# A change to a kernel

A Trainium2 kernel in Tile. Each change is traced through the code before it is run; then its result is given, and at the end why.

## The inputs

From the reference program:

~~~python
D_MODEL = 1024
BATCH = 1
SEQ = 256
DEPTH = 1
DEC_BATCH = 1
DEC_SEQ = 1024
PAST_LEN = 128
MIX_WIDTH = D_MODEL
MLA_WIDTH = MIX_WIDTH // 2
NA_WIDTH = MIX_WIDTH - MLA_WIDTH
MLA_HEADS = 8
MLA_V_DIM = MLA_WIDTH // MLA_HEADS
MLA_NOPE_DIM = 64
MLA_ROPE_DIM = 32
MLA_QK_DIM = MLA_NOPE_DIM + MLA_ROPE_DIM
Q_LORA_RANK = 384
KV_LORA_RANK = 256
ROPE_THETA = 10000.0
Q_BLOCK = 128
NA_HEADS = 8
NA_HEAD_DIM = NA_WIDTH // NA_HEADS
GRID_W = 64
NA_KH = 8
NA_KW = 16
IN_COLS = Q_LORA_RANK + KV_LORA_RANK + MLA_ROPE_DIM + 3 * NA_WIDTH
D_FF = int(math.ceil(8 * D_MODEL / 3 / 256)) * 256
EPS = 1e-6
NEG_INF = -1e30
kernel_name = "hymba_mla_natten_encoder"
_drawn_inputs = setup_inputs
def setup_inputs(seed: int = 0) -> dict:
    key = jax.random.key(seed)
    ks = jax.random.split(key, 20)
    f32 = jnp.float32
    def w(k, shape, fan_in):
        return jax.random.normal(k, shape, f32) * (fan_in ** -0.5)
    def gain(k, shape):
        return 1.0 + 0.05 * jax.random.normal(k, shape, f32)
    L = DEPTH
    return {
        "x_prompt": jax.random.normal(ks[0], (BATCH, SEQ, D_MODEL), f32),
        "x_sample": jax.random.normal(ks[1], (DEC_BATCH, DEC_SEQ, D_MODEL), f32),
        "attn_norm_g": gain(ks[2], (L, D_MODEL)),
        "w_in": w(ks[3], (L, D_MODEL, IN_COLS), D_MODEL),
        "q_norm_g": gain(ks[4], (L, Q_LORA_RANK)),
        "kv_norm_g": gain(ks[5], (L, KV_LORA_RANK)),
        "w_uq": w(ks[6], (L, Q_LORA_RANK, MLA_HEADS * MLA_QK_DIM), Q_LORA_RANK),
        "w_ukv": w(ks[7], (L, KV_LORA_RANK, MLA_HEADS * (MLA_NOPE_DIM + MLA_V_DIM)), KV_LORA_RANK),
        "na_rpb": 0.1 * jax.random.normal(ks[8], (L, NA_HEADS, 2 * NA_KH - 1, 2 * NA_KW - 1), f32),
        "mla_out_g": gain(ks[9], (L, MLA_WIDTH)),
        "na_out_g": gain(ks[10], (L, NA_WIDTH)),
        "w_o": w(ks[11], (L, MIX_WIDTH, D_MODEL), MIX_WIDTH),
        "ffn_norm_g": gain(ks[12], (L, D_MODEL)),
        "w_gate": w(ks[13], (L, D_MODEL, D_FF), D_MODEL),
        "w_up": w(ks[14], (L, D_MODEL, D_FF), D_MODEL),
        "w_down": w(ks[15], (L, D_FF, D_MODEL), D_FF),
        "final_norm_g": gain(ks[16], (D_MODEL,)),
    }
def setup_inputs(seed=0):
    import zlib
    import numpy as np
    out = dict(_drawn_inputs(seed))
    spreads = {}
    factors = {}
    for name, (base, spread) in spreads.items():
        noise = np.random.default_rng([zlib.crc32(name.encode()), seed]).standard_normal(out[name].shape)
        drawn = base * np.exp(spread * noise) if base else spread * noise
        out[name] = __import__('jax').numpy.asarray(drawn.astype(out[name].dtype))
    for name, factor in factors.items():
        out[name] = (out[name] * factor).astype(out[name].dtype)
    return out
~~~

## The kernel

This version passes the check below. Parts that the changes do not touch are left out, as marked.

~~~python
import math
from contextlib import ExitStack
import numpy as np
import concourse.bass as bass
import concourse.tile as tile
from concourse import mybir
from concourse.masks import make_identity
from concourse._compat import with_exitstack
F32 = mybir.dt.float32
F32R = mybir.dt.float32r
AF = mybir.ActivationFunctionType
ALU = mybir.AluOpType
AX = mybir.AxisListType
PSUM = bass.MemoryType.PSUM
P = 128
D = 1024
NTOK_P, NTOK_S = 256, 1024
NTOK = NTOK_P + NTOK_S
NT = NTOK // P
KC = D // P
QR, KVR, RD = 384, 256, 32
CW = QR + KVR + RD
HEADS = 8
PAIRS = HEADS // 2
DH = 64
DFF = 2816
NF = DFF // P
# ... lines 28 to 31 left out
CHUNKS = ((0, 256), (256, 512), (768, 512))
@with_exitstack
def encoder_trunk(ctx: ExitStack, tc: tile.TileContext, x_tm, g_attn, w_c, w_v, w_qk,
                  g_q, g_kv, w_qn, w_qr, w_k, w_uv, rpb_s, rpb_p, g_mix, w_o, g_ffn,
                  w_gate, w_up, w_down, g_fin, cos_k, sin_k, m_int, m_edge,
                  m_prompt, y):
    nc = tc.nc
    cT_d = tc.dram_tile([2, 5, P, NTOK], F32R, name="cT_d")
    kr_d = tc.dram_tile([2, RD, NTOK], F32R, name="kr_d")
# ... lines 41 to 46 stand in the diff
            kw["side"] = side
        if space:
            kw["space"] = space
        return tc.alloc_tile_pool(name=name, bufs=bufs, **kw)
    def load(out, in_):
        nc.sync.dma_start(out=out, in_=in_)
    def store(out, in_):
        nc.scalar.dma_start(out=out, in_=in_)
    def store_r(out, in_):
        nc.scalar.dma_start(out=out.bitcast(F32), in_=in_.bitcast(F32))
    def load_r(out, in_):
        nc.sync.dma_start(out=out.bitcast(F32), in_=in_.bitcast(F32))
    const = pool("const")
    ctx.enter_context(tc.manual_schedule(engines={mybir.EngineType.SP}))
    ident = const.tile([P, P], F32, name="ident")
    make_identity(nc, ident)
    mhalf = const.tile([P, 2], F32, name="mhalf")
    nc.vector.memset(mhalf, -0.5)
    def rstd_of(out, ss, n):
        w = out.shape[1]
        nc.gpsimd.tensor_scalar(out=out, in0=ss, scalar1=1.0 / n, scalar2=EPS,
                                op0=ALU.mult, op1=ALU.add)
        nc.gpsimd.tensor_tensor(out=out, in0=out, in1=mhalf[:, 0:w], op=ALU.pow)
    def split_w(hi, lo, raw):
        nc.gpsimd.tensor_scalar(out=hi, in0=raw, scalar1=1.0, scalar2=1.0, op0=ALU.mult,
                                op1=ALU.mult)
        nc.gpsimd.tensor_tensor(out=lo, in0=raw, in1=hi, op=ALU.subtract)
    def split_ps(hi, lo, ps):
        nc.scalar.copy(out=hi, in_=ps)
        nc.vector.tensor_sub(out=lo, in0=ps, in1=hi)
    def split_ps_scaled(hi, lo, ps, s):
        nc.scalar.activation(hi, ps, AF.Copy, scale=s)
        nc.vector.scalar_tensor_tensor(out=lo, in0=ps, scalar=s, in1=hi,
                                       op0=ALU.mult, op1=ALU.subtract)
    def mm3(out, sh, sl, mh, ml, first, last):
        nc.tensor.matmul(out, lhsT=sh, rhs=mh, start=first, stop=False)
        nc.tensor.matmul(out, lhsT=sh, rhs=ml, start=False, stop=False)
        nc.tensor.matmul(out, lhsT=sl, rhs=mh, start=False, stop=last)
# ... lines 85 to 98 left out
    wc = []
    def load_wc(kc):
        raw = rx.tile([P, CW], F32, name="wc_raw", bufs=2)
# ... lines 102 to 104 left out
        nc.scalar.copy(out=h, in_=raw)
        nc.vector.tensor_sub(out=l, in0=raw, in1=h)
        wc.append((h, l))
    def norm_tile(t):
# ... lines 109 to 111 left out
        ss = ra.tile([P, 1], F32, name="ssx", bufs=2)
        nc.scalar.activation(h, x, AF.Square, accum_out=ss)
# ... lines 114 to 117 left out
        for q in range(2):
            tr = px.tile([P, 4, P], F32, name="trh", bufs=2)
# ... lines 120 to 122 left out
            sl = (slice(None), slice(4 * q, 4 * q + 4), slice(t * P, (t + 1) * P))
            split_ps(hT_h[sl], hT_l[sl], tr)
    def latents(t):
        ts_ = slice(t * P, (t + 1) * P)
        pq = pa.tile([P, QR], F32, name="lat", bufs=3)
        pk = pa.tile([P, QR], F32, name="lat", bufs=3)[:, 0:KVR + RD]
        for kc in range(KC):
            wh, wl = wc[kc]
# ... lines 131 to 133 left out
        ss = ra.tile([P, 2], F32, name="ssc", bufs=2)
        r = ra.tile([P, 2], F32, name="rc", bufs=2)
# ... lines 136 to 138 left out
        t2 = ra.tile([P, RD], F32, name="kr_t", bufs=2)
        nc.scalar.copy(out=c[:, 0:QR], in_=pq)
# ... lines 141 to 171 left out
    def load_wr():
        for c in range(3):
            raw = rx.tile([P, CW], F32, name="wc_raw", bufs=2)[:, 0:256]
            load(raw, w_qr[:, c])
            split_w(wr[:, 0, c], wr[:, 1, c], raw)
    def rope_q(t, stg):
        ts_ = slice(t * P, (t + 1) * P)
# ... lines 179 to 181 left out
        pv = pr.rearrange("p (h d) -> p h d", d=RD)
        t1 = ra.tile([P, HEADS, RD], F32, name="qr1", bufs=2)
        t2 = ra.tile([P, HEADS, RD], F32, name="qr2", bufs=2)
# ... lines 185 to 192 left out
        tr = pa.tile([P, 4, P], F32, name="trr")
# ... lines 194 to 200 left out
    for kc in range(KC):
# ... lines 202 to 221 left out
    def qk_weights(i):
        raw = rb.tile([P, KC, P], F32, name="wqk_raw")
        load(raw, w_qk[i])
        wh = rb.tile([P, KC, P], F32R, name="wqk_h", bufs=2)
        wl = rb.tile([P, KC, P], F32R, name="wqk_l", bufs=2)
        split_w(wh, wl, raw)
        wqk[i] = wh, wl
    def qk_ftile(i):
        wh, wl = wqk[i]
        dst = rq if (i // 2) % 2 == 0 else rc
        nm = "qk"[i % 2]
        ab = [dst.tile([P, NTOK], F32R, name=f"{nm}{x}") for x in "ab"]
        kl = dst.tile([P, NTOK], F32R, name="kl") if nm == "k" else None
        for c0, cn in CHUNKS:
            o = pj.tile([P, 512], F32, name="pj", bufs=2)[:, 0:cn]
            sl = slice(c0, c0 + cn)
# ... lines 238 to 254 left out
    ra.release()
    pa.release()
    pb = pool("pb", space=PSUM)
    rV = pool("rV", side="right")
    V = rV.tile([P, NT, 512], F32, name="V")
    rv = pool("rv", side="right")
    wv = []
    for kc in range(KC):
        raw = rv.tile([P, 512], F32, name="wv_raw", bufs=6)
        load(raw, w_v[kc])
        h = rv.tile([P, 512], F32R, name=f"wv_h{kc}")
        l = rv.tile([P, 512], F32R, name=f"wv_l{kc}")
        nc.scalar.copy(out=h, in_=raw)
        nc.vector.tensor_sub(out=l, in0=raw, in1=h)
        wv.append((h, l))
    for t in range(NT):
        ts_ = slice(t * P, (t + 1) * P)
        pv = pb.tile([P, 512], F32, name="na_t", bufs=2)
        for kc in range(KC):
            mm3(pv, hT_h[:, kc, ts_], hT_l[:, kc, ts_], wv[kc][0], wv[kc][1],
                kc == 0, kc == KC - 1)
        nc.scalar.copy(out=V[:, t], in_=pv)
    rv.release()
# ... lines 278 to 290 stand in the diff
            src = bass.AP(rpb_s.tensor, off, [[ls - 1, 8], [31, 32], [1, 24]])
            load(g[8 * qr:8 * qr + 8].rearrange("p r h j -> p (r h) j"), src)
        bs = rc.tile([P, 2, 2, 384], F32, name="b_s")
        for hh in range(2):
            gv = g[:, :, hh, :].rearrange("p r (g j) -> p g r j", j=8)
            for e in range(2):
                for gg in range(3):
                    nc.gpsimd.tensor_tensor(
                        out=bs[:, hh, e, gg * P:(gg + 1) * P].rearrange("p (r j) -> p r j", j=8),
                        in0=gv[:, gg],
# ... lines 301 to 307 stand in the diff
                off = rpb_p.offset + p * 7 * 254 + (3 - qr) * 254 + 63 - 32 * T
                src = bass.AP(rpb_p.tensor, off, [[lp - 1, 32], [127, 8], [1, 64]])
                load(gp[32 * qr:32 * qr + 32, T].rearrange("p r h c -> p (r h) c"), src)
            for hh in range(2):
                for u in range(2):
                    us = slice(u * P, (u + 1) * P)
                    nc.gpsimd.tensor_tensor(
                        out=bp[:, T, hh, us].rearrange("p (r c) -> p r c", r=4),
                        in0=gp[:, T, :, hh, 32 * u:32 * u + 32],
                        in1=mp_s[:, T, us].rearrange("p (r c) -> p r c", r=4), op=ALU.add)
        return bs, bp
    def na_pair(p, bs, bp):
        (qa, qb, _), (ka, kb, kl) = qk[2 * p], qk[2 * p + 1]
        units = [("s", j) for j in range(8)] + [("p", j) for j in range(2)]
        for kind, j in units:
            if kind == "s":
                qt = 2 + j
                j0, j1 = max(j - 1, 0), min(j + 1, 7)
                kts = list(range(2 + j0, 3 + j1))
# ... lines 327 to 331 left out
            l = rc.tile([P, 2], F32, name="na_l", bufs=3)
            nm = rc.tile([P, 2], F32, name="na_m", bufs=3)
            o = pb.tile([P, 2, DH], F32, name="na_o", bufs=2)
            for hh in range(2):
                hs = slice(64 * hh, 64 * hh + 64)
# ... lines 337 to 343 left out
                elif j == 0:
                    bias = bs[:, hh, 1, P:3 * P]
                elif j == 7:
# ... lines 347 to 349 left out
                sb = rc.tile([P, 384], F32, name="na_sb", bufs=4)[:, 0:n]
                nc.vector.tensor_tensor_reduce(out=sb, in0=s, in1=bias, scale=-1.0, scalar=3e38,
                                               op0=ALU.add, op1=ALU.min,
                                               accum_out=nm[:, hh:hh + 1])
                nc.scalar.activation(sb, sb, AF.Exp, scale=-1.0, bias=nm[:, hh:hh + 1],
                                     accum_out=l[:, hh:hh + 1])
                tp = pb.tile([P, 384], F32, name="na_t", bufs=2)[:, 0:n]
                for i in range(len(kts)):
                    nc.tensor.transpose(tp[:, i * P:(i + 1) * P], sb[:, i * P:(i + 1) * P], ident)
                pt = rc.tile([P, 384], F32, name="na_pt", bufs=3)[:, 0:n]
                if hh == 0:
                    nc.scalar.copy(out=pt, in_=tp)
                else:
                    nc.vector.tensor_copy(out=pt, in_=tp)
                h = 2 * p + hh
                for i, kt in enumerate(kts):
                    nc.tensor.matmul(o[:, hh], lhsT=pt[:, i * P:(i + 1) * P],
                                     rhs=V[:, kt, h * DH:(h + 1) * DH],
# ... lines 368 to 374 stand in the diff
        bias = na_bias(p)
        na_pair(p, *bias)
        if p + 1 < PAIRS:
            for i in range(2):
                qk_weights(2 * p + 2 + i)
# ... lines 380 to 414 stand in the diff
        load(rv_, src)
# ... lines 416 to 456 stand in the diff
        a, n = CHUNKS[ch]
        load_r(x[r0:r0 + 32],
               rope_d[p // 2, :, hrow:hrow + 32, a:a + n].rearrange("s p t -> p s t"))
        return x
    def k_tile(p, i, ch):
        x = kp_slot[i] if ch == 0 else k_slot[p % 2][i]
        r0 = 64 - 32 * i
        a, n = ((0, 256), (256, 1024))[ch]
        if p < 2 and (ch == 1 or p == 0):
            load_r(x[r0:r0 + 32], kr_d[:, :, a:a + n].rearrange("s p t -> p s t"))
            if i == 1:
                nc.gpsimd.memset(x[0:32].bitcast(F32), 0.0)
        return x
# ... lines 470 to 483 stand in the diff
            for x, ps in zip(K[i], (pP, pS)):
                split_ps(x[rs, 0], x[rs, 1], ps[rs])
        pP, pS = project(wq, 0, 3, (0, 1))
        for i in range(2):
            put_q(Q[i][0], i, pP)
            put_q(Q[i][1], i, pS[:, 0:512])
        return Q, K, wq
    def project_rest(p, Q, wq):
        for i in range(2):
            Q[i].append(q_tile(p, i, 2))
        _, pS = project(wq, 0, 3, (2,))
        for i in range(2):
            put_q(Q[i][2], i, pS[:, 512:])
    def attend(p, Q, K, c_lo, c_hi, sample):
        ntok = NTOK_S if sample else NTOK_P
        base = NTOK_P if sample else 0
# ... lines 500 to 503 left out
        for c in range(c_lo, c_hi):
            at = p2.tile([P, 2, P], F32, name="at", bufs=2)
            for i in range(2):
                rows = slice(0, 96 if i == 0 else 128)
                q = Q[i][1 + c // 2] if sample else Q[i][0]
                k = K[i][1] if sample else K[i][0]
                q0 = (c % 2) * 256
                l = p2.tile([P, 2], F32, name="ml", bufs=3)
                nm = p2.tile([P, 2], F32, name="mm", bufs=3)
# ... lines 513 to 518 left out
                for u in range(2):
                    us = slice(u * P, (u + 1) * P)
                    qs = slice(q0 + u * P, q0 + (u + 1) * P)
                    S = s_tile()[:, 0:ntok]
# ... lines 523 to 527 left out
                    nc.scalar.activation(ex, S, AF.Exp, bias=nm[:, u:u + 1], scale=1.0,
                                         accum_out=l[:, u:u + 1])
                    for g in range(ngrp):
                        tp = pp.tile([P, 4, P], F32, name="tp", bufs=2)[:, 0:gk]
                        for j in range(gk):
                            kt = g * gk + j
                            nc.tensor.transpose(tp[:, j], ex[:, kt * P:(kt + 1) * P], ident)
                        split_ps(pt[0][g][:, :, us], pt[1][g][:, :, us], tp)
                oT = pp.tile([P, 512], F32, name="o", bufs=2)[:, 0:256]
                for kt in range(nkt):
                    vv = vt[base // P + kt][:, 2 * p + i].rearrange("p s d -> p (s d)")
# ... lines 539 to 543 left out
                os_ = p2.tile([P, 256], F32, name="os", bufs=2)
                nc.scalar.copy(out=os_, in_=oT)
                op = pp.tile([P, 512], F32, name="o", bufs=2)[:, 0:256]
                for u in range(2):
                    us = slice(u * P, (u + 1) * P)
                    nc.tensor.transpose(op[:, us], os_[:, us], ident)
                ob = p2.tile([P, 2, 2, DH], F32, name="ob", bufs=2)
                nc.scalar.copy(out=ob.rearrange("p u s d -> p (u s d)"), in_=op)
                r = p2.tile([P, 2], F32, name="mr", bufs=3)
                nc.vector.reciprocal(r, l)
                nc.gpsimd.tensor_tensor(out=ob[:, :, 0], in0=ob[:, :, 0], in1=ob[:, :, 1],
                                        op=ALU.add)
                nc.gpsimd.tensor_tensor(out=at[:, :, i * DH:(i + 1) * DH], in0=ob[:, :, 0],
                                        in1=r.unsqueeze(2).to_broadcast([P, 2, DH]),
# ... lines 558 to 629 stand in the diff
        rstd_of(r, ss, 512)
        for i in range(2):
# ... lines 632 to 736 stand in the diff
    s = np.arange(NTOK_S).reshape(16, 8, 8).transpose(1, 0, 2).reshape(-1)
    return p, s
def _constants():
    po, so = _order()
    inv = (np.float32(10000.0) ** (-np.arange(0, RD, 2, dtype=np.float32) / np.float32(RD))).astype(np.float32)
    pos = np.concatenate([po, so]).astype(np.float32)
    ang = pos[:, None] * inv[None, :]
    c, s = np.cos(ang).astype(np.float32), np.sin(ang).astype(np.float32)
    c2 = np.concatenate([c, c], axis=1)
    s2 = np.concatenate([-s, s], axis=1)
    out = {
        "cos_k": c2.reshape(NT, P, RD).transpose(1, 0, 2),
        "sin_k": s2.reshape(NT, P, RD).transpose(1, 0, 2),
    }
    r, i = np.arange(16), np.arange(8)
    qr, qi = [v.reshape(P, 1, 1, 1) for v in np.meshgrid(r, i, indexing="ij")]
    gg, kr, kj = np.arange(3).reshape(1, 3, 1, 1), r.reshape(1, 1, 16, 1), i.reshape(1, 1, 1, 8)
# ... lines 754 to 757 left out
    out["m_int"] = np.where(rows & cols, 0.0, NEG).reshape(P, 384)
    out["m_edge"] = np.where(rows, 0.0, NEG).reshape(P, 384)
    qc = (np.arange(2).reshape(2, 1, 1) * 32 + (np.arange(P) % 32).reshape(1, P, 1))
    kc = ((np.arange(256) // P) * 32 + np.arange(256) % 32).reshape(1, 1, 256)
    cs = np.clip(qc - 8, 0, 48)
    out["m_prompt"] = np.where((kc >= cs) & (kc < cs + 16), 0.0, NEG).transpose(1, 0, 2)
    return {k: np.ascontiguousarray(v, dtype=np.float32) for k, v in out.items()}
def _layout(inp):
    a = {k: np.asarray(v) for k, v in inp.items()}
    po, so = _order()
    w_in = a["w_in"][0]
    o3 = CW
    w_nat = w_in[:, o3:].reshape(D, 3, HEADS * DH)
    f = {}
    f["x_tm"] = np.concatenate([a["x_prompt"][0][po], a["x_sample"][0][so]], axis=0)
    f["g_attn"] = a["attn_norm_g"][0]
    f["w_c"] = w_in[:, :CW].reshape(KC, P, CW)
    f["w_v"] = w_nat[:, 2].reshape(KC, P, 512)
    f["w_qk"] = w_nat[:, 0:2].reshape(KC, P, 2, PAIRS, P).transpose(3, 2, 1, 0, 4).reshape(8, P, KC, P)
    f["g_q"] = a["q_norm_g"][0]
    f["g_kv"] = a["kv_norm_g"][0]
    wq = a["w_uq"][0].reshape(3, P, HEADS, 96)
    f["w_qn"] = wq[..., :64].reshape(3, P, PAIRS, P).transpose(2, 1, 0, 3)
    rp = wq[..., 64:]
    f["w_qr"] = rp.reshape(3, P, 256).transpose(1, 0, 2)
    wkv = a["w_ukv"][0].reshape(2, P, HEADS, 128)
    f["w_k"] = wkv[..., :64].reshape(2, P, PAIRS, P).transpose(2, 1, 0, 3)
    f["w_uv"] = wkv[..., 64:].reshape(2, P, 512)
    rpb = a["na_rpb"][0].reshape(PAIRS, 2, 15, 31).transpose(0, 2, 1, 3)
    f["rpb_s"] = np.stack([np.pad(rpb, ((0, 0), (8, 8), (0, 0), (0, 0)))] * 8)
# ... lines 788 to 796 stand in the diff
    return {k: np.ascontiguousarray(v) for k, v in f.items()}
_ORDER = ["x_tm", "g_attn", "w_c", "w_v", "w_qk", "g_q", "g_kv", "w_qn", "w_qr", "w_k", "w_uv",
          "rpb_s", "rpb_p", "g_mix", "w_o", "g_ffn", "w_gate", "w_up", "w_down", "g_fin",
          "cos_k", "sin_k", "m_int", "m_edge", "m_prompt"]
def kernel(**inputs):
    import concourse.bacc as _bacc
    from concourse.bass_utils import run_bass_kernel_spmd as _run
    f = _layout(inputs)
    nc = _bacc.Bacc("TRN2", target_bir_lowering=False, num_devices=1)
    arrays, args = {}, []
    for name in _ORDER:
        arrays[f"in_{name}_dram"] = f[name]
        args.append(nc.dram_tensor(f"in_{name}_dram", f[name].shape,
                                   mybir.dt.from_np(f[name].dtype), kind="ExternalInput").ap())
    args.append(nc.dram_tensor("out_0_dram", (NTOK, D), F32, kind="ExternalOutput").ap())
# ... lines 812 to 815 left out
    po, so = _order()
    yp = np.empty((1, NTOK_P, D), got.dtype)
    ys = np.empty((1, NTOK_S, D), got.dtype)
    yp[0, po] = got[:NTOK_P]
    ys[0, so] = got[NTOK_P:]
    return yp, ys
~~~

## The check

Each version is built for the chip and then run in the instruction-level simulator with its race detector on. The run must end, and the outputs must be finite and agree with the reference within bounds. A version can fail by a data race, a semaphore race, a deadlock, NaN or inf, wrong values, a read of memory that it has not written, or a refusal by the build. The simulator fills memory that was never written with NaN and refuses most reads of bytes that still belong to an earlier tile. Tile gives a tile its slot at its first write; tiles of one tag take their slots in the order in which the code first writes them, while other ready work may be reordered; a deadlock over slots is found when the kernel is built.

## Change 1, to the kernel above

~~~diff
--- before.py
+++ after.py
@@ -41,6 +41,8 @@
     a_d = tc.dram_tile([NTOK, 512], F32, name="a_d")
     b_d = tc.dram_tile([NTOK, 512], F32, name="b_d")
     rope_d = tc.dram_tile([2, 2, P, NTOK], F32R, name="rope_d")
+    act_d = [tc.dram_tile([P, NTOK], F32, name=f"act_d{f}") for f in range(NF)]
+    xm_d = [tc.dram_tile([P, D], F32, name=f"xm_d{t}") for t in range(NT)]
     def pool(name, bufs=1, side=None, space=None):
         kw = {"reuse_waits": "tile"}
         if side:
@@ -278,13 +280,14 @@
     qk_ftile(0)
     qk_ftile(1)
     rc = pool("rc", side="right")
-    mi_s = rc.tile([P, 2, 384], F32, name="mi_s")
-    mp_s = rc.tile([P, 2, 256], F32, name="mp_s")
+    rcm = pool("rcm", side="right")
+    mi_s = rcm.tile([P, 2, 384], F32, name="mi_s")
+    mp_s = rcm.tile([P, 2, 256], F32, name="mp_s")
     load(mi_s[:, 0], m_int)
     load(mi_s[:, 1], m_edge)
     load(mp_s, m_prompt)
     def na_bias(p):
-        g = rc.tile([P, 16, 2, 24], F32, name="g_s")
+        g = rcm.tile([P, 16, 2, 24], F32, name="g_s")
         ls = PAIRS * 31 * 62
         for qr in range(16):
             off = rpb_s.offset + p * 31 * 62 + (15 - qr) * 62 + 7
@@ -301,7 +304,7 @@
                         in1=mi_s[:, e, gg * P:(gg + 1) * P].rearrange("p (r j) -> p r j", j=8),
                         op=ALU.add)
         bp = rc.tile([P, 2, 2, 256], F32, name="b_p")
-        gp = rc.tile([P, 2, 4, 2, 64], F32, name="g_p")
+        gp = rcm.tile([P, 2, 4, 2, 64], F32, name="g_p")
         lp = PAIRS * 7 * 254
         for T in range(2):
             for qr in range(4):
@@ -368,7 +371,7 @@
                                      start=i == 0, stop=i == len(kts) - 1)
             r = rc.tile([P, 2], F32, name="na_r", bufs=3)
             nc.vector.reciprocal(r, l)
-            bt = rc.tile([P, 2, DH], F32, name="na_b", bufs=3)
+            bt = rc.tile([P, 2, DH], F32, name="na_b", bufs=6)
             nc.vector.tensor_mul(out=bt, in0=o, in1=r.unsqueeze(2).to_broadcast([P, 2, DH]))
             store(b_d[qt * P:(qt + 1) * P, p * P:(p + 1) * P], bt.rearrange("p a b -> p (a b)"))
     for p in range(PAIRS):
@@ -380,35 +383,27 @@
                 qk_ftile(2 * p + 2 + i)
     rq.release()
     p1.release()
+    rcm.release()
     rc.release()
     rV.release()
     rb.release()
     pb.release()
     pj.release()
-    lc = pool("lc")
-    lw = pool("lw")
-    lv = pool("lv")
-    p2 = pool("p2")
-    rslot = {}
-    def slot_pool(nm):
+    lstack, rslot = [], {}
+    for nm in ("lc", "lw", "ke", "kp", "qp", "qA", "lv0", "qC", "p2"):
+        rslot[nm] = pool(nm)
+        lstack.append(rslot[nm])
+    for nm in ("lv1", "ko", "rp", "qB"):
         rslot[nm] = pool(nm, side="right")
-    for nm in ("qC", "ke", "qA", "qB", "qk_p", "ko", "rp"):
-        slot_pool(nm)
-    rp = rslot["rp"]
+        lstack.append(rslot[nm])
+    lc, lw, p2, rp = (rslot[nm] for nm in ("lc", "lw", "p2", "rp"))
     k_slot = [[rslot["k" + x].tile([P, 2, 1024], F32R, name=f"mk{i}{x}") for i in range(2)]
               for x in "eo"]
     q_slot = [[rslot["q" + x].tile([P, 2, 512], F32R, name=f"mq{i}{x}") for i in range(2)]
               for x in "ABC"]
-    qp_slot = [rslot["qk_p"].tile([P, 2, 256], F32R, name=f"mqp{i}") for i in range(2)]
-    kp_slot = [rslot["qk_p"].tile([P, 2, 256], F32R, name=f"mkp{i}") for i in range(2)]
-    ppa = pool("ppa", space=PSUM, side="right")
-    pp = pool("pp", space=PSUM)
-    ppb = pool("ppb", space=PSUM)
-    s_count = [0]
-    def s_tile(which=None):
-        i = s_count[0] % 2 if which is None else which
-        s_count[0] = i + 1
-        return (ppa, ppb)[i].tile([P, 1024], F32, name=f"S{i}")
+    qp_slot = [rslot["qp"].tile([P, 2, 256], F32R, name=f"mqp{i}") for i in range(2)]
+    kp_slot = [rslot["kp"].tile([P, 2, 256], F32R, name=f"mkp{i}") for i in range(2)]
+    pv2 = pool("pv2", space=PSUM, side="right")
     def small_w(src, n):
         raw = lw.tile([P, 512], F32, name="w2_raw", bufs=2)
         rv_ = raw[:, 0:n * P].rearrange("p (a b) -> p a b", b=P)
@@ -416,41 +411,31 @@
         w = lw.tile([P, 2, 3, P], F32R, name="w2", bufs=3)
         split_w(w[:, 0, 0:n], w[:, 1, 0:n], rv_)
         return w
-    cT = [[None] * 5 for _ in range(2)]
-    for c in range(5):
-        for s in range(2):
-            cT[s][c] = lc.tile([P, NTOK], F32R, name=f"cT{s}{c}")
-            load_r(cT[s][c], cT_d[s, c])
-    def project(w, c0, nk, parts=(0, 1, 2)):
-        pS = s_tile()
-        pP = pp.tile([P, 512], F32, name="o", bufs=2)[:, 0:256] if 0 in parts else None
-        outs = [(pP, 0, 256), (pS[:, 0:512], 256, 512), (pS[:, 512:], 768, 512)]
-        outs = [outs[i] for i in parts]
-        for k in range(nk):
-            for n, (i, m) in enumerate(((0, 0), (0, 1), (1, 0))):
-                for o, a, w_ in outs:
-                    nc.tensor.matmul(o, lhsT=w[:, i, k], rhs=cT[m][c0 + k][:, a:a + w_],
-                                     start=k == 0 and n == 0, stop=k == nk - 1 and n == 2)
-        return pP, pS
     wv2 = []
     for c in range(2):
         raw = lw.tile([P, 512], F32, name="w2_raw", bufs=2)
         load(raw, w_uv[c])
-        wt = q_slot[2][c]
+        wt = q_slot[0][c]
         split_w(wt[:, 0], wt[:, 1], raw)
         wv2.append(wt)
+    cT = [[None] * 5 for _ in range(2)]
+    def load_cT(a, b, s):
+        x = lc.tile([P, b - a, NTOK], F32R, name=f"cT{s}{a}")
+        load_r(x, cT_d[s, a:b].rearrange("c p t -> p c t"))
+        for c in range(a, b):
+            cT[s][c] = x[:, c - a]
+    for s in range(2):
+        load_cT(3, 5, s)
     vt = []
-    for t2 in range(NT // 2):
-        pv = s_tile(0 if t2 < 3 else None).rearrange("p (u n) -> p u n", u=2)
-        for u in range(2):
-            t = 2 * t2 + u
-            ts_ = slice(t * P, (t + 1) * P)
-            for c in range(2):
-                mm3(pv[:, u], cT[0][3 + c][:, ts_], cT[1][3 + c][:, ts_],
-                    wv2[c][:, 0], wv2[c][:, 1], c == 0, c == 1)
-        v = lv.tile([P, 2 * HEADS, 2, DH], F32R, name=f"v{t2}")
-        split_ps(v[:, :, 0], v[:, :, 1], pv.rearrange("p u (h d) -> p (u h) d", d=DH))
-        vt += [v[:, 0:HEADS], v[:, HEADS:]]
+    for t in range(NT):
+        ts_ = slice(t * P, (t + 1) * P)
+        pv = pv2.tile([P, 512], F32, name="pv2", bufs=2)
+        for c in range(2):
+            mm3(pv, cT[0][3 + c][:, ts_], cT[1][3 + c][:, ts_], wv2[c][:, 0], wv2[c][:, 1],
+                c == 0, c == 1)
+        v = rslot[f"lv{t % 2}"].tile([P, HEADS, 2, DH], F32R, name=f"v{t}")
+        split_ps(v[:, :, 0], v[:, :, 1], pv.rearrange("p (h d) -> p h d", d=DH))
+        vt.append(v)
     def q_tile(p, i, ch):
         x = qp_slot[i] if ch == 0 else q_slot[(2 * p + ch - 1) % 3][i]
         r0, hrow = 64 - 32 * i, 32 * ((2 * p + i) % 4)
@@ -470,14 +455,61 @@
     def put_q(x, i, ps):
         rs = slice(64 * i, 64 * i + 64)
         split_ps_scaled(x[rs, 0], x[rs, 1], ps[rs], QSCALE)
+    def project_chunk(w, c0, nk, ch):
+        ps = pv2.tile([P, 512], F32, name="pv2", bufs=2)
+        a, n = CHUNKS[ch]
+        for k in range(nk):
+            mm3(ps[:, 0:n], w[:, 0, k], w[:, 1, k], cT[0][c0 + k][:, a:a + n],
+                cT[1][c0 + k][:, a:a + n], k == 0, k == nk - 1)
+        return ps
+    def project_first():
+        wk = small_w(w_k[0], 2)
+        load_cT(0, 3, 0)
+        wq = small_w(w_qn[0], 3)
+        load_cT(0, 3, 1)
+        K = [[k_tile(0, i, ch) for ch in range(2)] for i in range(2)]
+        Q = [[None, q_tile(0, i, 1)] for i in range(2)]
+        for i in range(2):
+            Q[i][0] = q_tile(0, i, 0)
+        for ch in range(3):
+            ps = project_chunk(wk, 3, 2, ch)
+            for i in range(2):
+                rs = slice(64 * i, 64 * i + 64)
+                x = K[i][0] if ch == 0 else K[i][1][:, :, 512 * (ch - 1):512 * ch]
+                split_ps(x[rs, 0], x[rs, 1], ps[rs, 0:CHUNKS[ch][1]])
+        for ch in (1, 0):
+            ps = project_chunk(wq, 0, 3, ch)
+            for i in range(2):
+                put_q(Q[i][ch], i, ps[:, 0:CHUNKS[ch][1]])
+        for x in [q_slot[0][1], qp_slot[1], q_slot[1][1], q_slot[2][1]]:
+            nc.gpsimd.memset(x[0:32].bitcast(F32), 0.0)
+        return Q, K, wq
+    cur = project_first()
+    pv2.release()
+    ppa = pool("ppa", space=PSUM, side="right")
+    pp = pool("pp", space=PSUM)
+    ppb = pool("ppb", space=PSUM)
+    s_count = [0]
+    def s_tile(which=None):
+        i = s_count[0] % 2 if which is None else which
+        s_count[0] = i + 1
+        return (ppa, ppb)[i].tile([P, 1024], F32, name=f"S{i}")
+    def project(w, c0, nk, parts=(0, 1, 2)):
+        pS = s_tile()
+        pP = pp.tile([P, 512], F32, name="o", bufs=2)[:, 0:256] if 0 in parts else None
+        outs = [(pP, 0, 256), (pS[:, 0:512], 256, 512), (pS[:, 512:], 768, 512)]
+        outs = [outs[i] for i in parts]
+        for k in range(nk):
+            for n, (i, m) in enumerate(((0, 0), (0, 1), (1, 0))):
+                for o, a, w_ in outs:
+                    nc.tensor.matmul(o, lhsT=w[:, i, k], rhs=cT[m][c0 + k][:, a:a + w_],
+                                     start=k == 0 and n == 0, stop=k == nk - 1 and n == 2)
+        return pP, pS
     def project_pair(p):
         wq = small_w(w_qn[p], 3)
         wk = small_w(w_k[p], 2)
         K = [[k_tile(p, i, ch) for ch in range(2)] for i in range(2)]
         Q = [[q_tile(p, i, ch) for ch in range(2)] for i in range(2)]
-        if p == 0:
-            for x in [qp_slot[1]] + [y[1] for y in q_slot]:
-                nc.gpsimd.memset(x[0:32].bitcast(F32), 0.0)
         pP, pS = project(wk, 3, 2)
         for i in range(2):
             rs = slice(64 * i, 64 * i + 64)
@@ -558,72 +590,56 @@
                                         op=ALU.mult)
             row = base + c * 256
             store(a_d[row:row + 256, p * P:(p + 1) * P].rearrange("(u t) f -> t u f", u=2), at)
-    cur = project_pair(0)
-    project_rest(0, cur[0], cur[2])
     for p in range(PAIRS):
+        attend(p, cur[0], cur[1], 0, 1, True)
+        if p == 0:
+            project_rest(0, cur[0], cur[2])
         attend(p, cur[0], cur[1], 0, 1, False)
         nxt = project_pair(p + 1) if p + 1 < PAIRS else None
-        attend(p, cur[0], cur[1], 0, 2, True)
+        attend(p, cur[0], cur[1], 1, 2, True)
         if nxt:
             project_rest(p + 1, nxt[0], nxt[2])
         attend(p, cur[0], cur[1], 2, 4, True)
         cur = nxt
-    p2.release()
-    lv.release()
-    lw.release()
-    lc.release()
-    for x in reversed(list(rslot.values())):
+    for x in reversed(lstack):
         x.release()
     ppb.release()
     pp.release()
     ppa.release()
-    r34 = pool("r34", side="right")
-    Hp = [r34.tile([P, KC, NTOK_P], F32R, name=f"Hp{s}") for s in range(2)]
-    xp = r34.tile([P, 2, D], F32, name="xp")
-    r34s = pool("r34s", side="right")
-    Hs = [r34s.tile([P, KC, NTOK_S], F32R, name=f"Hs{s}") for s in range(2)]
-    xs = r34s.tile([P, 8, D], F32, name="xs")
-    def xmid(t):
-        return xp[:, t] if t < 2 else xs[:, t - 2]
-    def H(s, t):
-        return Hp[s][:, :, t * P:(t + 1) * P] if t < 2 else Hs[s][:, :, (t - 2) * P:(t - 1) * P]
-    def Hc(s, kc, ch):
-        if ch == 0:
-            return Hp[s][:, kc]
-        return Hs[s][:, kc, (ch - 1) * 512:ch * 512]
-    r3 = pool("r3")
-    r3w = [pool("r3a"), pool("r3b")]
+    NQ = NTOK // 2
+    NS = NQ // 2
+    rS = pool("rS", side="right")
+    rY = pool("rY", side="right")
+    rA = pool("rA", side="right")
+    rB = pool("rB", side="right")
+    S = {1: [rS.tile([P, 4, NQ], F32R, name="S1", bufs=2) for x in "hl"]}
+    R = {b: (rA if b[0] == "1" else rB).tile([P, 4, NQ], F32, name="zA" if b[0] == "1" else "zB",
+                                             bufs=2) for b in ("11", "12", "21", "22")}
+    rm, rw, rt, rxm = r3 = [pool(nm) for nm in ("r3m", "r3w", "r3t", "r3x")]
     po = pool("po", space=PSUM)
-    gm = r3.tile([P, KC], F32, name="gm")
+    gm = rm.tile([P, KC], F32, name="gm")
+    gf = rm.tile([P, KC], F32, name="gf")
     load(gm, g_mix)
-    def load_wo(hf, kcs=range(KC)):
-        wo = []
-        for kc in kcs:
-            raw = r3.tile([P, 512], F32, name="wo_raw", bufs=2)
-            load(raw, w_o[kc, :, hf * 512:(hf + 1) * 512])
-            wt = r3w[hf].tile([P, 2, 512], F32R, name=f"wo{hf}{kc}")
-            nc.gpsimd.tensor_scalar(out=raw, in0=raw, scalar1=gm[:, kc:kc + 1], scalar2=1.0,
-                                    op0=ALU.mult, op1=ALU.mult)
-            split_w(wt[:, 0], wt[:, 1], raw)
-            wo.append(wt)
-        return wo
-    wo0 = load_wo(0)
-    def to_H(t, src):
-        for q in range(2):
-            tr = po.tile([P, 4, P], F32, name="tr", bufs=2)
-            for i in range(4):
-                kc = 4 * q + i
-                nc.tensor.transpose(tr[:, i], src[:, kc * P:(kc + 1) * P], ident)
-            split_ps(H(0, t)[:, 4 * q:4 * q + 4], H(1, t)[:, 4 * q:4 * q + 4], tr)
+    load(gf, g_ffn)
+    wo = []
+    for kc in range(KC):
+        raw = rm.tile([P, D], F32, name="m", bufs=3)
+        load(raw, w_o[kc])
+        wt = rw.tile([P, 2, D], F32R, name=f"wo{kc}")
+        nc.gpsimd.tensor_scalar(out=raw, in0=raw, scalar1=gm[:, kc:kc + 1], scalar2=1.0,
+                                op0=ALU.mult, op1=ALU.mult)
+        split_w(wt[:, 0], wt[:, 1], raw)
+        wo.append(wt)
     def mix_in(t):
         ts_ = slice(t * P, (t + 1) * P)
-        mx = r3.tile([P, D], F32, name="m", bufs=3)
+        mx = rm.tile([P, D], F32, name="m", bufs=3)
         load(mx[:, 0:512], a_d[ts_, :])
         load(mx[:, 512:], b_d[ts_, :])
-        load(xmid(t), x_tm[ts_, :])
-        mn = r3.tile([P, D], F32, name="m", bufs=3)
-        ss = r3.tile([P, 2], F32, name="ssm", bufs=2)
-        r = r3.tile([P, 2], F32, name="rm", bufs=2)
+        x = rxm.tile([P, D], F32, name="x", bufs=2)
+        load(x, x_tm[ts_, :])
+        mn = rm.tile([P, D], F32, name="m", bufs=3)
+        ss = rxm.tile([P, 2], F32, name="ssm", bufs=2)
+        r = rxm.tile([P, 2], F32, name="rm", bufs=2)
         for i in range(2):
             hs = slice(i * 512, (i + 1) * 512)
             nc.scalar.activation(mn[:, hs], mx[:, hs], AF.Square, accum_out=ss[:, i:i + 1])
@@ -632,105 +648,230 @@
             hs = slice(i * 512, (i + 1) * 512)
             nc.gpsimd.tensor_scalar(out=mn[:, hs], in0=mx[:, hs], scalar1=r[:, i:i + 1],
                                     scalar2=1.0, op0=ALU.mult, op1=ALU.mult)
-        to_H(t, mn)
-    def out_proj(t, hf, wo):
-        ps = po.tile([P, 512], F32, name="po", bufs=3)
-        for kc in range(KC):
-            mm3(ps, H(0, t)[:, kc], H(1, t)[:, kc], wo[kc][:, 0], wo[kc][:, 1],
-                kc == 0, kc == KC - 1)
-        xv = xmid(t)[:, hf * 512:(hf + 1) * 512]
-        nc.vector.tensor_add(out=xv, in0=ps, in1=xv)
-    def ffn_in(t):
-        h2 = r3.tile([P, D], F32, name="m", bufs=3)
-        ss = r3.tile([P, 1], F32, name="ssh", bufs=2)
-        r = r3.tile([P, 1], F32, name="rh", bufs=2)
-        nc.scalar.activation(h2, xmid(t), AF.Square, accum_out=ss)
+        mT = rt.tile([P, 2, KC, P], F32R, name="mT", bufs=2)
+        for q in range(2):
+            tr = po.tile([P, 4, P], F32, name="tr", bufs=2)
+            for i in range(4):
+                kc = 4 * q + i
+                nc.tensor.transpose(tr[:, i], mn[:, kc * P:(kc + 1) * P], ident)
+            split_ps(mT[:, 0, 4 * q:4 * q + 4], mT[:, 1, 4 * q:4 * q + 4], tr)
+        return mT, x
+    def out_proj(t, mT, x):
+        for hf in range(2):
+            hs = slice(hf * 512, (hf + 1) * 512)
+            ps = po.tile([P, 512], F32, name="po", bufs=2)
+            for kc in range(KC):
+                mm3(ps, mT[:, 0, kc], mT[:, 1, kc], wo[kc][:, 0, hs], wo[kc][:, 1, hs],
+                    kc == 0, kc == KC - 1)
+            nc.vector.tensor_add(out=x[:, hs], in0=ps, in1=x[:, hs])
+        store(xm_d[t], x)
+    def ffn_in(t, x):
+        h2 = rm.tile([P, D], F32, name="m", bufs=3)
+        ss = rxm.tile([P, 1], F32, name="ssh", bufs=2)
+        r = rxm.tile([P, 1], F32, name="rh", bufs=2)
+        nc.scalar.activation(h2, x, AF.Square, accum_out=ss)
         rstd_of(r, ss, D)
-        nc.vector.scalar_tensor_tensor(out=h2, in0=xmid(t), scalar=r, in1=gf_b,
+        nc.vector.tensor_scalar(out=h2, in0=x, scalar1=r, scalar2=1.0, op0=ALU.mult,
+                                op1=ALU.mult)
+        c0 = (t % 5) * P
+        for q in range(2):
+            dst = R[f"{q + 1}{t // 5 + 1}"]
+            tr = po.tile([P, 4, P], F32, name="tr", bufs=2)
+            for i in range(4):
+                kc = 4 * q + i
+                nc.tensor.transpose(tr[:, i], h2[:, kc * P:(kc + 1) * P], ident)
+            for i in range(4):
+                kc = 4 * q + i
+                if q == 0:
+                    nc.scalar.activation(dst[:, i, c0:c0 + P], tr[:, i], AF.Copy,
+                                         scale=gf[:, kc:kc + 1])
+                else:
+                    nc.vector.tensor_scalar(out=dst[:, i, c0:c0 + P], in0=tr[:, i],
+                                            scalar1=gf[:, kc:kc + 1], scalar2=1.0,
+                                            op0=ALU.mult, op1=ALU.mult)
+    B_OP = {1: ("11", ALU.add, "22"), 3: ("12", ALU.subtract, "22"), 6: ("11", ALU.add, "12"),
+            5: ("22",), 2: ("11",), 4: ("21", ALU.subtract, "11"), 7: ("21", ALU.add, "22")}
+    def build_S(m, cs, eng=None, into=None):
+        raw = R[B_OP[m][0]][:, :, cs]
+        if len(B_OP[m]) > 1:
+            a, op, b = B_OP[m]
+            raw = into
+            eng.tensor_tensor(out=raw, in0=R[a][:, :, cs], in1=R[b][:, :, cs], op=op)
+        nc.scalar.copy(out=S[m][0][:, :, cs], in_=raw)
+        nc.vector.tensor_sub(out=S[m][1][:, :, cs], in0=raw, in1=S[m][0][:, :, cs])
+    pm = [pool("pm0", space=PSUM, side="right")]
+    order = [t + 5 * u for t in range(5) for u in range(2)]
+    cur = mix_in(0)
+    for n, t in enumerate(order):
+        nxt = mix_in(order[n + 1]) if n + 1 < NT else None
+        out_proj(t, *cur)
+        ffn_in(t, cur[1])
+        if t >= 5:
+            c0 = (t - 5) * P
+            build_S(1, slice(c0, c0 + P), nc.gpsimd,
+                    rxm.tile([P, 4, P], F32, name="s1", bufs=2))
+        cur = nxt
+    for x in reversed(r3):
+        x.release()
+    po.release()
+    pm.append(pool("pm1", space=PSUM))
+    A_OP = {1: ("11", ALU.add, "22"), 3: ("11",), 6: ("21", ALU.subtract, "11"),
+            5: ("11", ALU.add, "12"), 2: ("21", ALU.add, "22"), 4: ("22",),
+            7: ("12", ALU.subtract, "22")}
+    M_OUT = {1: ((0, 0, "="), (1, 1, "=")), 3: ((0, 1, "="), (1, 1, "+")), 6: ((1, 1, "+"),),
+             5: ((0, 0, "-"), (0, 1, "+")), 2: ((1, 0, "="), (1, 1, "-")),
+             4: ((0, 0, "+"), (1, 0, "+")), 7: ((0, 0, "+"),)}
+    DONE = {5: ((0, 1),), 2: ((1, 1),), 4: ((1, 0),), 7: ((0, 0),)}
+    SEQ = (1, 3, 6, 5, 2, 4, 7)
+    l4 = [pool("l4a"), pool("l4z"), pool("l4b"), pool("l4c")]
+    SUM = {3: l4[3].tile([P, 4, NQ], F32, name="zc", bufs=2), 6: R["12"], 4: R["11"], 7: R["21"]}
+    for m in SEQ[1:]:
+        pl, nm, nb = {3: (l4[0], "S3", 2), 4: (l4[3], "zc", 2), 7: (rA, "zA", 2)}.get(
+            m, (l4[2], f"S{m}", 2))
+        S[m] = [pl.tile([P, 4, NQ], F32R, name=nm, bufs=nb) for x in "hl"]
+        for s in range(2):
+            cs = slice(s * NS, (s + 1) * NS)
+            build_S(m, cs, nc.gpsimd if m in (6, 4) else nc.vector,
+                    SUM[m][:, :, cs] if m in SUM else None)
+    def load_A(src, fp, blocks):
+        A = {}
+        for b in blocks:
+            A[b] = rY.tile([P, 4, P], F32, name=f"A{b}", bufs=2 if b == "22" else 1)
+            load(A[b], src[fp, int(b[0]) - 1, int(b[1]) - 1])
+        return A
+    def operand(A, m):
+        if len(A_OP[m]) == 1:
+            raw = A[A_OP[m][0]]
+        else:
+            a, op, b = A_OP[m]
+            raw = rY.tile([P, 4, P], F32, name="sum", bufs=2)
+            nc.gpsimd.tensor_tensor(out=raw, in0=A[a], in1=A[b], op=op)
+        hi = rY.tile([P, 4, P], F32R, name="wc", bufs=6)
+        lo = rY.tile([P, 4, P], F32R, name="wc", bufs=6)
+        nc.scalar.copy(out=hi, in_=raw)
+        nc.gpsimd.tensor_tensor(out=lo, in0=raw, in1=hi, op=ALU.subtract)
+        return hi, lo
+    def product(C, w, m, s):
+        ps = pm[s].tile([P, 512], F32, name=f"M{s}", bufs=4)[:, 0:NS]
+        cs = slice(s * NS, (s + 1) * NS)
+        for kc in range(4):
+            mm3(ps, w[0][:, kc], w[1][:, kc], S[m][0][:, kc, cs], S[m][1][:, kc, cs],
+                kc == 0, kc == 3)
+        for fi, T, op in M_OUT[m]:
+            o = C[:, fi, T * NQ + s * NS:T * NQ + (s + 1) * NS]
+            if op == "=":
+                nc.scalar.copy(out=o, in_=ps)
+            elif op == "+":
+                nc.vector.tensor_add(out=o, in0=ps, in1=o)
+            else:
+                nc.vector.tensor_sub(out=o, in0=o, in1=ps)
+    def finish(G, U, which, m, fp):
+        for fi, T in DONE.get(m, ()):
+            cs = slice(T * NQ, (T + 1) * NQ)
+            if which == 0:
+                nc.scalar.activation(G[:, fi, cs], G[:, fi, cs], AF.Silu)
+            else:
+                nc.vector.tensor_mul(out=U[:, fi, cs], in0=U[:, fi, cs], in1=G[:, fi, cs])
+                store(act_d[2 * fp + fi][:, cs], U[:, fi, cs])
+    for fp in range(NF // 2):
+        zp, zn = (rB, "zB") if fp % 2 else (l4[1], "z")
+        G, U = C = [zp.tile([P, 2, NTOK], F32, name=zn, bufs=2) for _ in range(2)]
+        src = (w_gate, w_up)
+        if fp == 0:
+            def first(m, i):
+                return operand(load_A(src[i], 0, [b for b in A_OP[m] if isinstance(b, str)]), m)
+            w13 = {(m, i): first(m, i) for m in (1, 3) for i in range(2)}
+            for s in range(2):
+                for m in (1, 3):
+                    for i in range(2):
+                        product(C[i], w13[m, i], m, s)
+            for m in SEQ[2:]:
+                for i in range(2):
+                    w = first(m, i)
+                    for s in range(2):
+                        product(C[i], w, m, s)
+                    finish(G, U, i, m, fp)
+        else:
+            for i in range(2):
+                A = load_A(src[i], fp, ("11", "22", "21", "12"))
+                for m in SEQ:
+                    w = operand(A, m)
+                    for s in range(2):
+                        product(C[i], w, m, s)
+                    finish(G, U, i, m, fp)
+    for x in reversed(l4):
+        x.release()
+    rB.release()
+    rA.release()
+    rY.release()
+    rS.release()
+    pm[1].release()
+    pm[0].release()
+    l5 = [pool("l5a"), pool("l5b")]
+    r5 = [pool("r5a", side="right"), pool("r5b", side="right"), pool("r5c", side="right")]
+    pd = pool("pd", space=PSUM)
+    gl_b = l5[1].tile([P, D], F32, name="gl_b")
+    def load_a(f, tb):
+        raw = l5[0].tile([P, NQ], F32, name="a_raw", bufs=2)
+        load(raw, act_d[f][:, tb * NQ:(tb + 1) * NQ])
+        a = r5[f * 3 // NF].tile([P, 2, NQ], F32R, name=f"a{f}")
+        nc.scalar.copy(out=a[:, 0], in_=raw)
+        nc.vector.tensor_sub(out=a[:, 1], in0=raw, in1=a[:, 0])
+        return a
+    def load_wd(f, hf):
+        raw = l5[0].tile([P, 512], F32, name="wd_raw", bufs=3)
+        load(raw, w_down[f, :, hf * 512:(hf + 1) * 512])
+        n = f % 6
+        w = (l5[0].tile([P, 2, 512], F32R, name="wdA", bufs=2) if n < 2 else
+             l5[1].tile([P, 2, 512], F32R, name="wdB", bufs=4))
+        split_w(w[:, 0], w[:, 1], raw)
+        return w
+    def acc(ps, f, a, w, t):
+        ts_ = slice(t * P, (t + 1) * P)
+        mm3(ps[t], a[f][:, 0, ts_], a[f][:, 1, ts_], w[:, 0], w[:, 1], f == 0, f == NF - 1)
+    def put(ps, t, x, hf):
+        hs = slice(hf * 512, (hf + 1) * 512)
+        nc.vector.tensor_add(out=x[t][:, hs], in0=ps[t], in1=x[t][:, hs])
+    def final(t, tb, x):
+        yo = l5[1].tile([P, D], F32, name="yo", bufs=2)
+        ss = l5[1].tile([P, 1], F32, name="ssy", bufs=2)
+        r = l5[1].tile([P, 1], F32, name="ry", bufs=2)
+        nc.scalar.activation(yo, x[t], AF.Square, accum_out=ss)
+        rstd_of(r, ss, D)
+        nc.vector.scalar_tensor_tensor(out=yo, in0=x[t], scalar=r, in1=gl_b,
                                        op0=ALU.mult, op1=ALU.mult)
-        to_H(t, h2)
-    mix_in(0)
-    wo1 = []
-    for t in range(NT):
-        if t + 1 < NT:
-            mix_in(t + 1)
-        out_proj(t, 0, wo0)
-        if 1 <= t <= KC:
-            wo1 += load_wo(1, [t - 1])
-    gf_b = r3w[1].tile([P, D], F32, name="gf_b")
-    load(gf_b, g_ffn.partition_broadcast(P))
-    for t in range(NT):
-        out_proj(t, 1, wo1)
-        ffn_in(t)
-    for x in r3w[::-1]:
-        x.release()
-    r3.release()
-    po.release()
-    r4g = pool("r4g")
-    r4 = pool("r4")
-    pf = pool("pf", space=PSUM)
-    def ffn_w(src, nm, bufs):
-        pl = r4g if nm == "gu" else r4
-        raw = r4g.tile([P, KC, P], F32, name="w_raw", bufs=2)
-        load(raw, src)
-        h = pl.tile([P, KC, P], F32R, name=nm, bufs=bufs)
-        l = pl.tile([P, KC, P], F32R, name=nm, bufs=bufs)
-        split_w(h, l, raw)
-        return h, l
-    def gate_up(f):
-        ah = r4.tile([P, NTOK], F32R, name="ah", bufs=3)
-        al = r4.tile([P, NTOK], F32R, name="al", bufs=3)
-        sg = r4g.tile([P, NTOK], F32, name="sg")
-        for which, src in (("g", w_gate), ("u", w_up)):
-            w = ffn_w(src[f], "gu", 5)
-            for ch, (c0, cn) in enumerate(CHUNKS):
-                sl = slice(c0, c0 + cn)
-                ps = pf.tile([P, 512], F32, name=which, bufs=3)[:, 0:cn]
-                for kc in range(KC):
-                    mm3(ps, w[0][:, kc], w[1][:, kc], Hc(0, kc, ch), Hc(1, kc, ch),
-                        kc == 0, kc == KC - 1)
-                if which == "g":
-                    nc.scalar.activation(sg[:, sl], ps, AF.Silu)
-                else:
-                    nc.vector.tensor_mul(out=sg[:, sl], in0=ps, in1=sg[:, sl])
-                    nc.scalar.copy(out=ah[:, sl], in_=sg[:, sl])
-                    nc.vector.tensor_sub(out=al[:, sl], in0=sg[:, sl], in1=ah[:, sl])
-        wd = ffn_w(w_down[f].rearrange("p (a b) -> p a b", b=P), "wd", 4)
-        wd = [x.rearrange("p a b -> p (a b)") for x in wd]
-        return ah, al, wd
-    def down(group, last):
-        for t in range(NT):
-            ts_ = slice(t * P, (t + 1) * P)
-            for hf in range(2):
-                hs = slice(hf * 512, (hf + 1) * 512)
-                ps = pf.tile([P, 512], F32, name="d", bufs=2)
-                for n, (ah, al, wd) in enumerate(group):
-                    mm3(ps, ah[:, ts_], al[:, ts_], wd[0][:, hs], wd[1][:, hs],
-                        n == 0, n == len(group) - 1)
-                xv = xmid(t)[:, hs]
-                nc.vector.tensor_add(out=xv, in0=ps, in1=xv)
-            if last:
-                yo = r4g.tile([P, KC, P], F32, name="w_raw", bufs=2).rearrange("p a b -> p (a b)")
-                ss = r4.tile([P, 1], F32, name="ssy", bufs=2)
-                r = r4.tile([P, 1], F32, name="ry", bufs=2)
-                nc.scalar.activation(yo, xmid(t), AF.Square, accum_out=ss)
-                rstd_of(r, ss, D)
-                nc.vector.scalar_tensor_tensor(out=yo, in0=xmid(t), scalar=r, in1=gl_b,
-                                               op0=ALU.mult, op1=ALU.mult)
-                store(y[ts_, :], yo)
-    gl_b = r4.tile([P, D], F32, name="gl_b")
-    load(gl_b, g_fin.partition_broadcast(P))
-    group = []
-    for f in range(NF):
-        group.append(gate_up(f))
-        if len(group) == 2:
-            down(group, f == NF - 1)
-            group = []
-    pf.release()
-    r4.release()
-    r4g.release()
-    r34s.release()
-    r34.release()
+        row = tb * NQ + t * P
+        store(y[row:row + P, :], yo)
+    NLAST = 5
+    for tb in range(2):
+        a, x = {}, []
+        for hf in range(2):
+            ps = [pd.tile([P, 512], F32, name="d", bufs=8) for _ in range(5)]
+            tail = NLAST if tb == 1 and hf == 1 else 0
+            for f in range(NF - tail):
+                if hf == 0:
+                    a[f] = load_a(f, tb)
+                w = load_wd(f, hf)
+                for t in range(5):
+                    acc(ps, f, a, w, t)
+                if hf == 0 and f == 4:
+                    if tb == 0:
+                        load(gl_b, g_fin.partition_broadcast(P))
+                    for t in range(5):
+                        x.append(l5[1].tile([P, D], F32, name="x5", bufs=8))
+                        load(x[t], xm_d[tb * 5 + t])
+            wl = [load_wd(f, hf) for f in range(NF - tail, NF)]
+            for t in range(5):
+                for i, f in enumerate(range(NF - tail, NF)):
+                    acc(ps, f, a, wl[i], t)
+                put(ps, t, x, hf)
+                if hf == 1:
+                    final(t, tb, x)
+    pd.release()
+    for p_ in reversed(l5):
+        p_.release()
+    for p_ in reversed(r5):
+        p_.release()
     const.release()
 def _order():
     p = np.arange(NTOK_P).reshape(4, 2, 32).transpose(1, 0, 2).reshape(-1)
@@ -788,9 +929,9 @@
     f["rpb_p"] = np.stack([np.pad(rpb[:, 4:11], ((0, 0), (0, 0), (0, 0), (48, 48)))] * 32)
     f["g_mix"] = np.concatenate([a["mla_out_g"][0], a["na_out_g"][0]]).reshape(KC, P).T
     f["w_o"] = a["w_o"][0].reshape(KC, P, D)
-    f["g_ffn"] = a["ffn_norm_g"][0]
-    f["w_gate"] = a["w_gate"][0].reshape(KC, P, NF, P).transpose(2, 1, 0, 3)
-    f["w_up"] = a["w_up"][0].reshape(KC, P, NF, P).transpose(2, 1, 0, 3)
+    f["g_ffn"] = a["ffn_norm_g"][0].reshape(KC, P).T
+    f["w_gate"] = a["w_gate"][0].reshape(2, 4, P, NF // 2, 2, P).transpose(3, 4, 0, 2, 1, 5)
+    f["w_up"] = a["w_up"][0].reshape(2, 4, P, NF // 2, 2, P).transpose(3, 4, 0, 2, 1, 5)
     f["w_down"] = a["w_down"][0].reshape(NF, P, D)
     f["g_fin"] = a["final_norm_g"]
     f.update(_constants())
~~~

### Trace

1. Hunks, in order.
 - New DRAM tiles `act_d[f]` [128,1280] and `xm_d[t]` [128,1024].
 - `mi_s`, `mp_s`, `g_s`, `g_p` move to pool `rcm`; `na_b` goes from 3 to 6 buffers.
 - The MLA pools are re-sided into `lstack`; `pv2` is a new PSUM pool.
 - `wv2` uses `q_slot[0]`; cT loads are batched; `vt` is one tile per token tile.
 - `project_first` is new, and the attend order changes.
 - The output projection streams x through `xm_d`.
 - Gate/up becomes seven block products (tags `zA`, `zB`, `zc`, `z`, `S*`, `wc`, `M0`, `M1`).
 - Down becomes a separate pass with `pd`.
 - Host layouts change for `g_ffn`, `w_gate`, `w_up`.

2. `rcm` is opened after `rc` on the right and released just before it, so the stack order holds. `na_b` grows by 3×512 = 1536 bytes; that phase's total cannot be formed because of left-out lines.

3. MLA release. `for x in reversed(lstack)` frees qB, rp, ko, lv1 on the right, then p2, qC, lv0 down to lc on the left. That is last-in first-out on each side. PSUM: `pv2` holds 2 banks and is released before ppa 2, pp (o 2, tp 2) and ppb 2 are used, 8 in all.

4. Does `wt = q_slot[0][c]` get overwritten by `q_tile(0, i, 1)`, which picks `q_slot[(0+1-1)%3]` = slot 0? It does, but every `vt` matmul reading `wv2` is traced earlier, so the rope load carries a tracked write-after-read. The SP queue is kept in program order; that load waits on matmuls fed by `load_cT(3, 5, s)`, issued earlier. No cycle.

5. Are rows 0:32 of the i=1 tiles written before attend reads 128 rows? The memset list has `q_slot[0][1], qp_slot[1], q_slot[1][1], q_slot[2][1]`; K is zeroed inside `k_tile` for p<2. Nope rows 64:128 come from `put_q` for Q and from `split_ps` for K, rope rows 32:64 from `load_r`. All covered, and the memset also removes the leftover `wv2` rows.

6. Attend order. For p=0, `attend(..., 0, 1, True)` uses c=0, hence `Q[i][1]`, present from `project_first`. `Q[i][2]` is appended by `project_rest` before c=2. For p+1, ch 1 takes slot (2p+2)%3, unlike the live 2p%3 and (2p+1)%3; ch 2 takes 2p%3 after c=1 was traced. `qp_slot` and `kp_slot` are rewritten after the prompt attend. Tag `w2` has 3 buffers with wk0, wq0, wq1 live; wk1 takes wk0's, already consumed.

7. Mix phase. `order` is 0,5,1,6,…,4,9. `x` and `mT` have 2 buffers, exactly current and next. `store(xm_d[t], x)` follows the second add. `ffn_in` writes `R["1u"]` for q=0 and `R["2u"]` for q=1 at column (t%5)*128. `build_S(1, ...)` runs at t≥5, when tile t-5 has filled R11 and tile t has filled R22. PSUM: tr 2 + po 2 + pm0 4 = 8.
 GpSimd operands here (`raw`, `into`, R) are all SBUF. PSUM reads are on ScalarE and VectorE only, as the Trainium skill's PSUM page requires.

8. Block algebra. A[fi,k] comes from the layout (fp, fi, kblock, p, kc, col); B[k,T] is R. Products: M1=(A11+A22)(B11+B22), M2=(A21+A22)B11, M3=A11(B12−B22), M4=A22(B21−B11), M5=(A11+A12)B22, M6=(A21−A11)(B11+B12), M7=(A12−A22)(B21+B22). `M_OUT` gives C11=M1−M5+M4+M7, C12=M3+M5, C21=M2+M4, C22=M1+M3+M6−M2. These are Strassen's identities. In SEQ 1,3,6,5,2,4,7 each region's first entry is "=", and `DONE` names (0,1) at 5, (1,1) at 2, (1,0) at 4, (0,0) at 7, each the last contribution.

9. Do in-place sums destroy a later operand? m=3 writes `zc` from R12, R22; m=6 writes R12, which nothing uses after; m=5 reads R22; m=2 reads R11; m=4 overwrites R11 after M1, M6 and M2 used it; m=7 overwrites R21 after m=4 read it. S4 needs two `zc` slots; the second waits for SUM[3], whose last reader is the S3 split. S7 takes the `zA` slots after R11 and R12 die (R12 feeds S6, R11 feeds S4). Odd fp takes `zB` after R21/R22; 2×1280 = 4×640 floats, so sizes match.

10. `wc` has 6 buffers, yet `w13` builds four operands, 8 tiles, before any product. Does this lock? Tiles 7 and 8, for (3,1), need tiles 1 and 2, for (1,0), freed. Their last reader is the s=1 product of (1,0), written after the s=0 product of (3,1). That s=1 product needs S1, tiles 1–2 and the first `M1` bank; its outputs are C columns of s=1, and none depends on (3,1). Only SP is manually scheduled, so this ready work may go ahead on TensorE. SP's later `A11` load waits for the (3,1) split, but nothing in the freeing chain needs a later load. `A11` itself with 1 buffer: the (3,1) load waits for tiles 5 and 6, which have slots. The cycle does not exist.

11. Space in the gate/up phase, which is tight. Right: rS 20480; rY 5×2048 + 2×2048 + 6×2048 = 26624; rA 20480; rB 20480; 88064 bytes. Left: l4a 20480, l4z 20480, l4b 61440, l4c 20480 = 122880. Sum 210944, plus ident 512 and padded mhalf 32 = 211488. The SBUF page gives about 208 KiB usable; about 1,300 bytes remain. Other tiles of `const`, if any, stand in left-out lines. Mix phase: 88064 + 12288 + 65536 + 16384 + 12288 = 194560 plus small tiles, which fits.

12. Down. `act_d[2*fp+fi][:, cs]` is stored for both T and both fi, then read as `act_d[f][:, tb*NQ:...]`; Tile tracks DRAM tiles. Five of 8 `d` banks are live per half. The tail holds f=17..21, f%6 = 5,0,1,2,3: two wdA (of 2), three wdB (of 4). Starts at f==0 and stops at f==21 hold per bank. `x5` with 8 buffers: tb=1's tiles 4 and 5 wait for tb=0's finals, earlier in program. `gl_b` is loaded at tb 0, f 4, before `final`. Right 22×5120 = 112640 and left about 81 KB fit.

13. Weighing. Algebra, first writes and slot order all close. The riskiest new access is the 8-over-6 `wc` build; it closes because `product(C[0], w13[1, 0], 1, 1)` depends on nothing from operand (3,1). Remaining doubt is the margin of about 1,300 bytes and the unseen pools of the NA phase. The forecast is a pass.

Verdict before the run: it passes the check (chance of passing: 80 in 100).

### Result

The version passed the check.

## Why change 1 passed

A near version deadlocked:

~~~text
DeadlockException: Deadlock detected!
Tile A21_9141 (needed by I-9142, InstDMACopy from kernel.py::54) is waiting for a slot of tag 'A21' (without tag= or offset=, a tile's tag is its name) of pool 'rY' (bufs=1); all of that tag's slots are held by A21_9133.
If the tiles on a line above must be live at the same time, raise bufs= for their tag or give some of them another tag.
  line 946, in kernel: with tile.TileContext(nc, schedule_with_timeline_sim=True) as tc:
~~~

From that version to this one (the hunks that bear on the fault; 10 others are left out):

~~~diff
--- before.py
+++ after.py
@@ -724,24 +724,29 @@
     DONE = {5: ((0, 1),), 2: ((1, 1),), 4: ((1, 0),), 7: ((0, 0),)}
     SEQ = (1, 3, 6, 5, 2, 4, 7)
-    l4 = [pool("l4a"), pool("l4z"), pool("l4b")]
+    l4 = [pool("l4a"), pool("l4z"), pool("l4b"), pool("l4c")]
+    SUM = {3: l4[3].tile([P, 4, NQ], F32, name="zc", bufs=2), 6: R["12"], 4: R["11"], 7: R["21"]}
     for m in SEQ[1:]:
-        S_hi[m] = l4[0 if m in (3, 6) else 2].tile([P, 4, NQ], F32R, name=f"Sh{m}")
+        pl, nm, nb = {3: (l4[0], "S3", 2), 4: (l4[3], "zc", 2), 7: (rA, "zA", 2)}.get(
+            m, (l4[2], f"S{m}", 2))
+        S[m] = [pl.tile([P, 4, NQ], F32R, name=nm, bufs=nb) for x in "hl"]
         for s in range(2):
-            split_S(m, slice(s * NS, (s + 1) * NS))
-    def load_A(src, fp):
+            cs = slice(s * NS, (s + 1) * NS)
+            build_S(m, cs, nc.gpsimd if m in (6, 4) else nc.vector,
+                    SUM[m][:, :, cs] if m in SUM else None)
+    def load_A(src, fp, blocks):
         A = {}
-        for b, bufs in (("11", 2), ("22", 2), ("21", 1), ("12", 1)):
-            A[b] = rY.tile([P, 4, P], F32, name=f"A{b}", bufs=bufs)
+        for b in blocks:
+            A[b] = rY.tile([P, 4, P], F32, name=f"A{b}", bufs=2 if b == "22" else 1)
             load(A[b], src[fp, int(b[0]) - 1, int(b[1]) - 1])
         return A
     def operand(A, m):
-        hi = rY.tile([P, 4, P], F32R, name="wc", bufs=7)
-        lo = rY.tile([P, 4, P], F32R, name="wc", bufs=7)
         if len(A_OP[m]) == 1:
             raw = A[A_OP[m][0]]
         else:
             a, op, b = A_OP[m]
-            raw = lo.bitcast(F32)
+            raw = rY.tile([P, 4, P], F32, name="sum", bufs=2)
             nc.gpsimd.tensor_tensor(out=raw, in0=A[a], in1=A[b], op=op)
+        hi = rY.tile([P, 4, P], F32R, name="wc", bufs=6)
+        lo = rY.tile([P, 4, P], F32R, name="wc", bufs=6)
         nc.scalar.copy(out=hi, in_=raw)
         nc.gpsimd.tensor_tensor(out=lo, in0=raw, in1=hi, op=ALU.subtract)
@@ -770,10 +775,11 @@
                 store(act_d[2 * fp + fi][:, cs], U[:, fi, cs])
     for fp in range(NF // 2):
-        G, U = (l4[1].tile([P, 2, NTOK], F32, name="z", bufs=4) for _ in range(2))
-        C = (G, U)
+        zp, zn = (rB, "zB") if fp % 2 else (l4[1], "z")
+        G, U = C = [zp.tile([P, 2, NTOK], F32, name=zn, bufs=2) for _ in range(2)]
         src = (w_gate, w_up)
         if fp == 0:
-            A = [load_A(x, 0) for x in src]
-            w13 = {(m, i): operand(A[i], m) for m in (1, 3) for i in range(2)}
+            def first(m, i):
+                return operand(load_A(src[i], 0, [b for b in A_OP[m] if isinstance(b, str)]), m)
+            w13 = {(m, i): first(m, i) for m in (1, 3) for i in range(2)}
             for s in range(2):
                 for m in (1, 3):
@@ -782,5 +788,5 @@
             for m in SEQ[2:]:
                 for i in range(2):
-                    w = operand(A[i], m)
+                    w = first(m, i)
                     for s in range(2):
                         product(C[i], w, m, s)
~~~

The place most easily broken is the first gate/up round, where blocks of A come through tags with one buffer. The near version ran `A = [load_A(x, 0) for x in src]`, asking for gate's and up's blocks at once, with `("21", 1)`. The message says the second A21 waits for a slot held by the first. The first A21 is likely gate's. Its last reader is `operand(A[0], 2)`, which the loop writes after `operand(A[1], 6)`, the first reader of up's A21. `wc` tiles are first written in code order, so `operand(A[0], 2)` cannot get its `wc` tiles before `operand(A[1], 6)` does: a cycle.

The passing code loads per operand: `return operand(load_A(src[i], 0, [b for b in A_OP[m] if isinstance(b, str)]), m)`. Each block's only reader is then the operand built at once, so the next A21 waits only for earlier work.

Four operands over six `wc` slots also drain: the s=1 product of (1, 0) needs nothing from (3, 1). Later rounds load one `i` at a time, so the readers of i=0 precede those of i=1.

The deciding rule is the slot rule stated with the check, and the message's "all of that tag's slots are held".

On a chip. No chip run of this version is shown, and a pass in the simulator leaves that open.

The trace in hindsight. The forecast was right. Step 10 decided it: it followed `A11` with one buffer and eight `wc` tiles over six slots, and both drain as it says. The byte sums recount: 210944 for gate/up, 211488 with the two `const` tiles, 194560 for the mix phase, 112640 for the right side of down.

The gap is that A21 and A12, also with one buffer, were not walked through m = 6, 5, 2 and 7; A21 is the tag that locked in the near version. Steps 2 and 11 rested on left-out lines for the NA total and the rest of `const`; the pass settles that both fit.

To carry over. When several operands are built from blocks held in single-buffer tags, list for each tag the last reader of one load and the first reader of the next. If that last reader is written after that first reader and the two share an in-order tag, the build locks; loading each block just before its only reader avoids this.
